# A change to a kernel

A Trainium2 kernel in raw Bass. Each change is traced through the code before it is run; then its result is given, and at the end why.

## The inputs

From the reference program:

~~~python
D_MODEL = 1024
BATCH = 1
SEQ = 256
DEPTH = 1
CHUNK = 64
Q_BLOCK = 128
EPS = 1e-6
FOX_HEADS = 4
FOX_DIM = 128
GDN_HEADS = 4
GDN_DK = 128
GDN_DV = 128
GDN_CONV = 4
SB_HEADS = 4
SB_DIM = 128
MEM_TOKENS = 256
MEM_HEADS = 4
MEM_DIM = 128
D_FF = 2816
FFN_CONV = 3
N_BRANCH = 3
FOX_W = FOX_HEADS * FOX_DIM
GDN_KW = GDN_HEADS * GDN_DK
GDN_VW = GDN_HEADS * GDN_DV
SB_W = SB_HEADS * SB_DIM
MEM_W = MEM_HEADS * MEM_DIM
IN_SPLITS = (
    FOX_W, FOX_W, FOX_W, FOX_HEADS,
    GDN_KW, GDN_KW, GDN_VW, GDN_HEADS, GDN_HEADS, GDN_VW,
    SB_W, SB_W, SB_W,
    N_BRANCH * D_MODEL,
)
N_IN = sum(IN_SPLITS)
D_MIX = D_MODEL
N_ATTN_HEADS = 8
ATTN_HEAD_DIM = 64
D_ATTN = N_ATTN_HEADS * ATTN_HEAD_DIM
D_POOL = D_MIX - D_ATTN
POOL_WINDOWS = (2, 4, 8, 16)
N_POOL_GROUPS = len(POOL_WINDOWS)
POOL_GROUP_DIM = D_POOL // N_POOL_GROUPS
D_IN = 3 * D_ATTN + D_POOL
MOBA_BLOCK = 256
MOBA_TOPK = 3
Q_CHUNK = 32
N_MEM = 256
XA_HEADS = 4
XA_HEAD_DIM = D_MODEL // XA_HEADS
def setup_inputs(seed=0):
    out = dict(first_inputs(seed))
    for name, value in second_inputs(seed + 1).items():
        if name != "x":
            out[name + "_2"] = value
    return out
def setup_inputs(seed=0):
    import zlib
    import numpy as np
    out = dict(_drawn_inputs(seed))
    spreads = {}
    factors = {'norm_mix': 3.277,
     'fox_qnorm': 8.0,
     'fox_knorm': 8.0,
     'gdn_onorm': 6.936,
     'gate_bias': 8.0,
     'norm_xq': 8.0,
     'norm_mem': 8.0,
     'mq_norm': 8.0,
     'mk_norm': 8.0,
     'norm_ffn': 12.602,
     'ffn_conv_b': 24.774,
     'ffn1_pre_g_2': 64.0,
     'ffn1_post_g_2': 64.0,
     'mix_pre_g_2': 48.081,
     'pool_scale_2': 56.432,
     'mix_post_g_2': 54.945,
     'xa_pre_g_2': 8.0,
     'mem_g_2': 6.633,
     'xa_post_g_2': 63.22,
     'ffn2_pre_g_2': 64.0,
     'ffn2_post_g_2': 64.0}
    for name, (base, spread) in spreads.items():
        noise = np.random.default_rng([zlib.crc32(name.encode()), seed]).standard_normal(out[name].shape)
        drawn = base * np.exp(spread * noise) if base else spread * noise
        out[name] = __import__('jax').numpy.asarray(drawn.astype(out[name].dtype))
    for name, factor in factors.items():
        out[name] = (out[name] * factor).astype(out[name].dtype)
    return out
~~~

## The kernel

This version passes the check below. Parts that the changes do not touch are left out, as marked.

~~~python
from contextlib import ExitStack
import numpy as np
import concourse.bass as bass
from concourse import mybir
F32 = mybir.dt.float32
F32R = mybir.dt.float32r
ALU = mybir.AluOpType
ACT = mybir.ActivationFunctionType
AX_X = mybir.AxisListType.X
P = 128
T = 256
NT = T // P
D = 1024
KD = D // P
HD = 128
NH = 4
DFF = 2816
KF = DFF // P
EPS = 1e-6
NEG = -1e30
CH = 64
RING = 3
LEAD = 2
# ... lines 24 to 32 left out
def param_columns():
    col, n = {}, 0
    for name, rows in [("norm_mix", 8), ("norm_xq", 8), ("norm_mem", 8), ("norm_ffn", 8), ("ffn1_pre_g_2", 8),
                       ("mix_pre_g_2", 8), ("xa_pre_g_2", 8), ("mem_g_2", 8), ("ffn2_pre_g_2", 8),
                       ("gdn_conv", 48), ("fox_qnorm", 1), ("fox_knorm", 1), ("gdn_onorm", 1),
                       ("mq_norm", 1), ("mk_norm", 1)]:
        col[name] = n
        n += rows
    first = n
    n = 128
    for name, rows in [("ffn_conv", 3 * 2 * KF), ("ffn_conv_b", 2 * KF), ("gate_bias", 24), ("pool_scale_2", 4)]:
        col[name] = n
        n += rows
    return col, first, n
class Plan:
# ... lines 48 to 54 stand in the diff
        self.number[(name, *args)] = self.count[engine]
        self.engine[name] = engine
    def take(self, user, banks, reader):
        self.bank_wait[user] = [r for r in dict.fromkeys(self.bank_read.get(b) for b in banks) if r]
        for b in banks:
            self.bank_read[b] = reader
def build_chunks(w):
    out = []
    def kpn(a):
        return a.rearrange("(k p) n -> p k n", p=P)
    def cols(name, c0, x, banks, evac, **k):
        out.append(dict(kind="A", srcs=[((0, 256), kpn(w[name][:, c0:c0 + 256]))], x=x, banks=banks, evac=evac, **k))
    turn = [0]
    def two_banks():
        turn[0] += 1
# ... lines 70 to 84 stand in the diff
    out.append(dict(kind="S", srcs=[((0, 8), kpn(w[win][:, GB:GB + 8])), ((8, 12), kpn(w[win][:, FF:FF + 4])),
                                    ((12, P), kpn(w[win][:, GZ:GZ + P - 12]))], x="x", banks=(2,), evac="rows"))
    for what, c0 in (("fq", FQ), ("fk", FK)):
# ... lines 88 to 90 left out
    for what, c0 in (("sq", SQ), ("sk", SK)):
# ... lines 92 to 96 left out
    for i in range(12):
        wide(win, GATES + 256 * i, "x", "add", to="gate", i=i)
    for br in BRANCHES:
        name = ("w_oa", "w_ob", "w_oc")[br]
# ... lines 101 to 121 stand in the diff
                b = 2 * (left % 4)
# ... lines 123 to 148 stand in the diff
def build_plan(chunks):
    pl = Plan()
    pl.chunks = chunks
# ... lines 152 to 158 stand in the diff
            for link_ in links:
                if i < len(link_):
                    place(link_[i])
        side[:] = [chain for chain in side if chain]
    def place(s):
        if callable(s):
            s()
        else:
            pl.add(*s)
    def drain():
        while side:
            hook()
    def split(c):
# ... lines 172 to 178 stand in the diff
        elif ch["x"] in ("x", "m1", "m2"):
# ... lines 180 to 188 stand in the diff
        if ch["kind"] in "AWOS":
            if "f" in ch:
                reader = ("cd", ch["i"]) if ch["f"] == 0 else ("ua" if ch["part"] == "up" else "ga", ch["f"], ch["i"])
            else:
                reader = end[ev]
# ... lines 194 to 210 stand in the diff
            pl.add("dve", "rows0")
        elif ev == "conv":
# ... lines 213 to 219 left out
        elif ev == "gate":
            pl.add("dve", "ga", ch["f"], ch["i"])
            late.append(("act", "fs", ch["f"], ch["i"]))
# ... lines 223 to 237 stand in the diff
                pl.add("act", "ca", i)
                pl.add("dve", "cd", i)
            rest = [("dve", "fm", f, i), ("act", "fh", f, i), ("dve", "fl", f, i)]
            if f == 0:
                late.extend([("act", "fs", f, i)] + rest)
            else:
# ... lines 244 to 261 stand in the diff
        ready[into] = ("nl", name)
    def hn(*jobs):
        links = [[("act", "hn_sq", jobs[0])]]
        for n, job in enumerate(jobs):
# ... lines 266 to 282 left out
    def attend(kind, h):
        lane = kind, h
        return [[("pe", "sc", *lane), ("dve", "sm", *lane), ("act", "ex", *lane), ("dve", "pn", *lane)],
                [("pe", "pt", *lane), ("act", "pc", *lane)],
                [("pe", "pv", *lane), ("act", "oc", *lane)] + ([] if kind == "fox" else [("dve", "ol", *lane)])]
# ... lines 288 to 291 left out
    pl.add("pool", "consts")
    pl.add("pe", "params")
# ... lines 294 to 300 stand in the diff
    for _ in range(7):
        mm(c)
# ... lines 303 to 313 left out
    for _ in range(4):
# ... lines 315 to 323 left out
    if not any(chain is b for chain in side):
        side.append(b)
    for _ in range(6):
# ... lines 327 to 330 left out
    if not any(chain is b for chain in side):
        side.append(b)
    for _ in range(2):
# ... lines 334 to 336 left out
    for _ in range(12):
# ... lines 338 to 341 left out
    drain()
    for nth, br in enumerate(BRANCHES):
# ... lines 344 to 364 left out
    ready["x"] = ("mixl",)
    pl.add("pool", "mem_load")
    mm(c)
# ... lines 368 to 381 stand in the diff
        mm(c)
        c += 1
    drain()
    side.append(hn("mq0", "mq1"))
    mm(c)
    norm_scale("mem_g_2")
# ... lines 388 to 463 stand in the diff
    assert c == n, (c, n)
    return pl
def two_blocks_kernel(nc, w, out):
    chunks = build_chunks(w)
    plan = build_plan(chunks)
    COL, n_first, n_cols = param_columns()
    with ExitStack() as fixed:
        def sb(name, shape, dt=F32, stack=fixed):
            return stack.enter_context(nc.sbuf_tensor(name, shape, dt))
# ... lines 473 to 478 left out
        ident = sb("ident", [P, P])
        ones = sb("ones", [P, P])
        cmask = sb("cmask", [P, NT, T])
        pcol = sb("pcol", [P, 3 * P])
        small = sb("small", [P, 64])
        eps = small[:, 0:1]
        ms = small[:, 32:34]
        rn = small[:, 34:36]
# ... lines 487 to 533 left out
        xs = sb("xs", [P, NT, D], stack=r2p)
        gain = sb("gain", [P, D], stack=r2p)
# ... lines 536 to 558 left out
        pin = sb("pin", [P, 4, T], stack=r5)
# ... lines 560 to 562 left out
        y5h = sb("y5h", [P, KD, T], F32R, stack=r5)
        y5l = sb("y5l", [P, KD, T], F32R, stack=r5)
        S5 = [sb(f"S5{i}", [P, 512], stack=r5) for i in range(2)]
        PT5 = [sb(f"PT5{i}", [P, 512], stack=r5) for i in range(2)]
        poolw = sb("poolw", [P, 4, P], stack=r5)
        win = sb("win", [P, 2, T], stack=r5)
# ... lines 569 to 574 stand in the diff
        def sem(name):
            return fixed.enter_context(nc.semaphore(name))
        pe_done, act_done, dve_done, pool_done = (sem(s) for s in ("pe_done", "act_done", "dve_done", "pool_done"))
        DONE = {"pe": pe_done, "act": act_done, "dve": dve_done, "pool": pool_done}
# ... lines 579 to 582 left out
        def at(name, *args):
            return plan.number[(name, *args)]
        landed, used = [], [0] * RING
        for c, ch in enumerate(chunks):
# ... lines 587 to 589 left out
        last = {ch["name"]: c for c, ch in enumerate(chunks) if ch["kind"] == "R"}
# ... lines 591 to 593 left out
        LAST_NORM = {last["ffn1_w_down_2"]: "ffn1_pre_g_2", last["w_out_2"]: "mix_pre_g_2", last["xa_wo_2"]: "xa_pre_g_2",
# ... lines 595 to 618 left out
        prow = gates[:, 0:3, 0:P]
        lev_tmp = [gates[:, 15, i * P:(i + 1) * P] for i in range(2)]
        xs1 = gates[:, 16:24, :].rearrange("p a b -> p (a b)").rearrange("p (t d) -> p t d", t=NT)
        BOTH = {"x": xhl, "m1": mhl, "m2": m2hl}
        XHL = {"x": (xh, xl), "m1": (mh, ml), "m2": (m2h, m2l), "ym": (y2h, y2l), "y5": (y5h, y5l),
# ... lines 624 to 626 left out
        NORM = {"norm_mix": (x, xh, xl), "norm_xq": (x, xh, xl), "norm_ffn": (x, xh, xl), "norm_mem": (memx, mh, ml),
# ... lines 628 to 631 left out
        def pcolumn(name, i=0):
            return pcol[:, COL[name] + i:COL[name] + i + 1]
        HN = {}
# ... lines 635 to 648 left out
        def lane(kind, h):
# ... lines 650 to 666 left out
        def _(sp):
# ... lines 668 to 683 left out
        def _(pool):
            linked = [0]
            def link(ins):
                linked[0] += 1
                ins.then_inc(pool_link, 1)
                pool.wait_ge(pool_link, linked[0])
            def select(outp, inp, pattern, base, cm, fill, op=ALU.is_ge):
                return pool.affine_select(out=outp, in_=inp, pattern=pattern, compare_op=op, fill=fill,
                                          base=base, channel_multiplier=cm)
# ... lines 693 to 731 left out
            def l_mask(t, l):
# ... lines 733 to 739 left out
                pool.tensor_tensor(gMs[l % 2][:, :, :], gM[:, :, :], lev[:, l, :].unsqueeze(1).to_broadcast([P, NH, P]),
                                   ALU.mult).then_inc(pool_done, 1)
            def mem_load():
                pool.wait_ge(dve_done, at("mixl", 3))
                pool.dma_start(memx[:, :, :], w["mem"].rearrange("(t p) d -> p t d", p=P)).then_inc(mem_in, 16)
                pool.memset(small[:, 60:61], 0.0).then_inc(pool_done, 1)
            def gain_load(i):
                if i:
                    pool.wait_ge(dve_done, at("post2", POSTS[i - 1], 1))
                else:
                    pool.wait_ge(dve_done, at("nl", "norm_ffn", 3))
                name = ("ffn1_post_g_2", "mix_post_g_2", "xa_post_g_2", "ffn2_post_g_2")[i]
                pool.dma_start(gain[:, :], w[name].to_broadcast([P, D])).then_inc(gains_in, 16)
                pool.memset(small[:, 61:62], 0.0).then_inc(pool_done, 1)
            def mem2_load():
                pool.wait_ge(dve_done, at("nd", "norm_mem", 1))
                pool.dma_start(memx[:, :, :], w["mem_2"].rearrange("(t p) d -> p t d", p=P)).then_inc(mem2_in, 16)
                pool.memset(small[:, 62:63], 0.0).then_inc(pool_done, 1)
            def pool_tables():
                pool.wait_ge(dve_done, at("nl", "mix_pre_g_2", 3))
                pool.dma_start(poolw[:, :, :], w["pool_w_2"].rearrange("(g c) d -> c g d", c=P)).then_inc(pw_in, 16)
# ... lines 761 to 769 left out
        def _(pe):
            def params():
# ... lines 772 to 778 stand in the diff
                slot, (Xh, Xl), b = c % RING, XHL[ch["x"]], ch["banks"]
                if part == 0:
# ... lines 781 to 787 stand in the diff
                if ch["kind"] in "SA":
                    if ch["kind"] == "S":
# ... lines 790 to 794 left out
                    for k in ks:
                        if k % 2 == 0 and part == 0 and c in plan.fresh and plan.fresh[c]:
                            pe.wait_ge(dve_done, at(*plan.fresh[c], k // 2))
# ... lines 798 to 808 stand in the diff
                                        skip_group_check=True)
                elif ch["kind"] == "O":
# ... lines 811 to 816 left out
                elif ch["kind"] == "V":
                    for kk in range(2 * part, 2 * part + 2):
                        k = 4 * ch["half"] + kk
                        if k % 2 == 0 and c in plan.fresh and plan.fresh[c]:
                            pe.wait_ge(dve_done, at(*plan.fresh[c], k // 2))
                        for t in range(NT):
                            for i, (v, a) in enumerate(((Xh, wh), (Xh, wl), (Xl, wh))):
# ... lines 824 to 837 stand in the diff
                pe.wait_ge(dve_done, at("nd", name, 1))
                for step in plan.bank_wait[("nt", name, j)]:
                    pe.wait_ge(DONE[plan.engine[step[0]]], at(*step))
# ... lines 841 to 847 stand in the diff
                for i in range(3):
                    ins = pe.matmul(bank(4 + i // 2)[0:4, (i % 2) * T:(i % 2 + 1) * T], ident[0:12, 4 * i:4 * i + 4], R12,
# ... lines 850 to 859 left out
            def hn_sum(job):
                dst, sq, rr, b, *_ = HN[job]
# ... lines 862 to 867 stand in the diff
                    pe.wait_ge(dve_done, at("hn_mul", HN_BEFORE[job]))
                pe.matmul(bank(b), ones[:, :], flat(sq[:]), start=True, stop=True).then_inc(pe_done, 1)
# ... lines 870 to 999 left out
            def pv(kind, h):
                s_, pt_, b, *_ = lane(kind, h)
                pe.wait_ge(act_done, at("pc", kind, h))
                if kind in ("mem", "xa", "moba", "fox"):
                    pe.wait_ge(act_done, at("copy", chunk_of({"mem": "mv", "xa": "xv1", "moba": "bv", "fox": "fv"}[kind], None)))
# ... lines 1005 to 1030 left out
                pe.matmul(bank(6)[:, 0:T], sv_[:, 0, h * HD:(h + 1) * HD], S1[:, 0:T], start=True, stop=False)
                pe.matmul(bank(6)[:, P:T], sv_[:, 1, h * HD:(h + 1) * HD], S1[:, T:T + P], start=False, stop=True).then_inc(pe_done, 1)
            def pl_mm(g):
# ... lines 1034 to 1042 stand in the diff
            linked = [0]
            def link(ins):
                linked[0] += 1
                ins.then_inc(act_link, 1)
                act.wait_ge(act_link, linked[0])
            nc.scalar.preload_act_table_set(LOG_EXP)
            def tables(phase):
                ins = nc.scalar.preload_act_table_set(LOG_EXP)
                act.activation(small[:, 59:60], eps, ACT.Copy).then_inc(act_done, 1)
            def hi(c):
# ... lines 1053 to 1055 left out
                act.activation(whi[c % RING][:, :], raw[c % RING][:, :], ACT.Copy).then_inc(act_done, 1)
            def ns(name, t):
                src, junk = NORM[name][0], (xs1 if name == "norm_mix" else xs)
# ... lines 1059 to 1064 left out
                if name in ("norm_xq", "norm_ffn", "ffn1_pre_g_2"):
                    act.wait_ge(dve_done, at("resid", LAST_ROWS[name], t))
                elif name in LAST_ROWS:
                    act.wait_ge(dve_done, at("post2", LAST_ROWS[name], t))
# ... lines 1069 to 1085 stand in the diff
                act.activation(ealog, alog, ACT.Exp)
                act.activation(EBR, GBR, ACT.Exp, scale=-1.0)
                link(act.activation(E2, W2, ACT.Abs))
                link(act.activation(E2, E2, ACT.Exp, scale=-1.0))
                act.activation(E2, E2, ACT.Ln, bias=1.0).then_inc(act_done, 1)
            def rows4():
                act.wait_ge(dve_done, at("rows3"))
                act.activation(EGC, gc[:, :], ACT.Exp)
                act.activation(ETAIL, TAIL, ACT.Exp).then_inc(act_done, 1)
            def cv_mul(c):
# ... lines 1096 to 1098 left out
                for m in range(2):
                    ins = act.activation(dst[:, 2 * (i % 2) + m, :], bank(chunks[c]["banks"][0])[:, m * T:(m + 1) * T], ACT.Copy,
                                         scale=pcolumn("gdn_conv", 3 * 12 + 2 * i + m))
# ... lines 1102 to 1113 left out
            def gzs():
# ... lines 1115 to 1117 left out
                act.activation(small[:, 59:60], eps, ACT.Copy).then_inc(act_done, 1)
            def gsig(br):
                g = gates[:, 8 * br:8 * br + 8, :]
                act.wait_ge(dve_done, at("add", chunk_of("gate", 11)))
# ... lines 1122 to 1129 left out
            def hn_r(job):
                dst, sq, rr, b, g, inv, f, gate = HN[job]
# ... lines 1132 to 1160 left out
            def ex(kind, h):
# ... lines 1162 to 1166 left out
                src = s_ if kind in ("fox", "moba") else bank(b)
                for t in range(NT):
                    ins = act.activation(s_[:, t * T:(t + 1) * T], src[:, t * T:(t + 1) * T], ACT.Exp, bias=nm[:, t:t + 1],
                                         scale=f, accum_out=rs[:, t:t + 1])
# ... lines 1171 to 1205 left out
            def z_oc(h):
                act.wait_ge(pe_done, at("z_o", h))
                act.activation(sq_[:, h, :], bank(6)[:, 0:T], ACT.Copy).then_inc(act_done, 1)
            def yh(br):
# ... lines 1210 to 1213 left out
                act.activation(ybh[br][:, :, :], (fq_, gq_, sq_)[br][:, :, :], ACT.Copy).then_inc(act_done, 1)
            def mixh(q):
                act.wait_ge(dve_done, at("mix", q))
                act.activation(xh[:, 2 * q:2 * q + 2, :], gates[:, 2 * q:2 * q + 2, :], ACT.Copy).then_inc(act_done, 1)
# ... lines 1218 to 1238 left out
                ins.then_inc(act_done, 1)
            def fh(f, i):
# ... lines 1241 to 1258 stand in the diff
            linked = [0]
            def link(ins):
                linked[0] += 1
                ins.then_inc(dve_link, 1)
                dve.wait_ge(dve_link, linked[0])
            def lo(c):
                dve.wait_ge(act_done, at("hi", c))
# ... lines 1266 to 1284 stand in the diff
                dve.tensor_copy(R12, bank(chunks[chunk_of("rows", None)]["banks"][0])[0:12, 0:T]).then_inc(dve_done, 1)
            def rows1():
# ... lines 1287 to 1290 left out
                dve.tensor_scalar(W2[:, 0, :], bank(5)[0:4, 0:T], fbias, -1.0, ALU.add, ALU.mult).then_inc(dve_done, 1)
            def rows3():
# ... lines 1293 to 1307 left out
                dve.tensor_tensor(TAIL.rearrange("h (j c) -> h j c", c=CH), gcv[:, :, CH - 1:CH].to_broadcast([4, T // CH, CH]), gcv,
                                  ALU.subtract).then_inc(dve_done, 1)
            def rows5():
                dve.wait_ge(act_done, at("rows4"))
                dve.tensor_tensor(BEGC, BETA, EGC, ALU.mult).then_inc(dve_done, 1)
# ... lines 1313 to 1323 left out
                        ins = dve.scalar_tensor_tensor(d, bank(chunks[c]["banks"][0])[:, m * T:(m + 1) * T - s],
                                                       pcolumn("gdn_conv", (3 - s) * 12 + 2 * i + m), d, ALU.mult, ALU.add)
# ... lines 1326 to 1328 left out
            def hn_mul(job):
                dst, sq, rr, b, g, inv, f, gate = HN[job]
# ... lines 1331 to 1378 left out
            def r_s(t, j):
                dve.wait_ge(pe_done, at("r_o", t, j))
                last = (j + 1) * CH - 1
# ... lines 1382 to 1410 left out
            def ol(kind, h):
# ... lines 1412 to 1438 left out
            def yl_(br):
                dve.wait_ge(act_done, at("yh", br))
                dve.tensor_tensor(ybl[br][:, :, :], (fq_, gq_, sq_)[br][:, :, :], ybh[br][:, :, :], ALU.subtract).then_inc(dve_done, 1)
# ... lines 1442 to 1447 left out
                    ins = dve.tensor_tensor(g, g, bank(ch["banks"][q]).rearrange("p (a b) -> p a b", a=2), ALU.mult)
# ... lines 1449 to 1455 left out
            def mixl(q):
                dve.wait_ge(act_done, at("mixh", q))
# ... lines 1458 to 1477 stand in the diff
                for s in (1, 2):
                    for a, c in enumerate(pair(0, i)):
                        for m in range(2):
                            d = CA[i % 2][:, a, m * T + s:(m + 1) * T]
                            ins = dve.scalar_tensor_tensor(d, bank(chunks[c]["banks"][0])[:, m * T:(m + 1) * T - s],
                                                           pcolumn("ffn_conv", (2 - s) * 2 * KF + a * KF + 2 * i + m), d,
                                                           ALU.mult, ALU.add)
# ... lines 1485 to 1487 left out
            def halves(c):
                b = chunks[c]["banks"][0]
                return banks[:, b:b + 2, :].rearrange("p m (h t) -> p m t h", h=2)
            def add(c):
                ch = chunks[c]
                dve.wait_ge(pe_done, at("mm", c, 1))
                i = 2 * ch["i"]
                if ch["to"] == "gate" and i == 0:
                    dve.wait_ge(pool_done, at("consts2"))
                dve.tensor_reduce(TO[ch["to"]][:, i:i + 2, :], halves(c), AX_X, ALU.add).then_inc(dve_done, 1)
            def ga(f, i):
# ... lines 1499 to 1502 left out
                dve.tensor_reduce(mat(CA[i % 2][:, 0, :]), halves(c), AX_X, ALU.add).then_inc(dve_done, 1)
            def ua(f, i):
                c = pair(f, i)[1]
                dve.wait_ge(pe_done, at("mm", c, 1))
                dve.tensor_reduce(mat(CA[i % 2][:, 1, :]), halves(c), AX_X, ALU.add).then_inc(dve_done, 1)
            def fm(f, i):
                dve.wait_ge(act_done, at("fs", f, i))
                dve.tensor_tensor(SG[i % 2][:, :], SG[i % 2][:, :], CA[i % 2][:, 1, :], ALU.mult).then_inc(dve_done, 1)
            def fl(f, i):
                dve.wait_ge(act_done, at("fh", f, i))
                dve.tensor_tensor(hl[:, 2 * i:2 * i + 2, :], mat(SG[i % 2]), hh[:, 2 * i:2 * i + 2, :], ALU.subtract).then_inc(dve_done, 1)
            def pl_win(g):
# ... lines 1515 to 1522 left out
                    cur = nxt
                link(dve.tensor_tensor(cur, cur, rcnt[:, g, :], ALU.mult))
# ... lines 1525 to 1531 stand in the diff
            run(dve, "dve", steps)
def kernel(**inputs):
# ... lines 1534 to 1537 left out
    col, _, n = param_columns()
    packed = np.zeros((3 * P, P), np.float32)
    for name, r in col.items():
        rows = flat.pop(name).reshape(-1, P)
# ... lines 1542 to 1553 left out
~~~

## The check

Each version is built for the chip and then run in the instruction-level simulator with its race detector on. The run must end, and the outputs must be finite and agree with the reference within bounds. A version can fail by a data race, a semaphore race, a deadlock, NaN or inf, wrong values, a read of memory that it has not written, or a refusal by the build. The simulator fills memory that was never written with NaN and refuses most reads of bytes that still belong to an earlier tile.

## Change 1, to the kernel above

~~~diff
--- before.py
+++ after.py
@@ -48,7 +48,7 @@
     def __init__(self):
         self.steps, self.number, self.engine = [], {}, {}
         self.count = {"pe": 0, "act": 0, "dve": 0, "pool": 0}
-        self.chunks, self.bank_read, self.bank_wait, self.ready, self.fresh = [], {}, {}, {}, {}
+        self.norm_base, self.chunks, self.bank_read, self.bank_wait, self.ready, self.fresh = {}, [], {}, {}, {}, {}
     def add(self, engine, name, *args):
         self.count[engine] += 1
         self.steps.append((engine, name, args))
@@ -70,15 +70,16 @@
         return (0, 1) if turn[0] % 2 else (2, 3)
     def wide(name, c0, x, evac, banks=None, **k):
         out.append(dict(kind="W", srcs=[((0, 256), kpn(w[name][:, c0:c0 + 256]))], x=x, banks=banks or two_banks(), evac=evac, **k))
-    def vals(name, c0, x, evac, **k):
-        banks = two_banks()
-        for half in range(2):
+    def vals(name, c0, x, evac, banks=None, halves=(0, 1), **k):
+        banks = banks or two_banks()
+        for half in halves:
             out.append(dict(kind="V", half=half, srcs=[((0, 512), kpn(w[name][512 * half:512 * half + 512, c0:c0 + 512]))],
                             x=x, banks=banks, evac=evac if half else None, **k))
-    def rows(name, n, x, evac):
-        for j in range(n):
-            out.append(dict(kind="R", j=j, last=j == n - 1, srcs=[((0, 1024), kpn(w[name][256 * j:256 * j + 256, :]))],
-                            x=x, banks=(4, 5, 6, 7), evac=evac if j == n - 1 else None, name=name))
+    def rows(name, n, x, evac, base, order=None):
+        for nth, j in enumerate(order or range(n)):
+            out.append(dict(kind="R", j=j, first=nth == 0, last=nth == n - 1,
+                            srcs=[((0, 1024), kpn(w[name][256 * j:256 * j + 256, :]))],
+                            x=x, banks=tuple(range(base, base + 4)), evac=evac if nth == n - 1 else None, name=name))
     win = "w_in"
     for i in range(6):
         cols(win, GQ + 256 * i, "x", (i % 2,), "conv", i=i)
@@ -101,21 +102,21 @@
         for i in range(2):
             out.append(dict(kind="O", srcs=[((0, 512), kpn(w[name][:, 512 * i:512 * i + 512]))], x="y%d" % br, br=br,
                             i=i, banks=(2 * i, 2 * i + 1), evac="gated"))
-    rows("w_out", 4, "x", "resid")
+    rows("w_out", 4, "x", "resid", 4)
     for i in range(2):
         wide("w_mkv", 256 * i, "m1", "add", to="mk", i=i)
     for i in range(2):
         wide("w_mq", 256 * i, "x", "add", to="mq", i=i)
     vals("w_mkv", 512, "m1", "vcopy", to="mv")
-    def xa_k(i):
-        wide("xa_wkv_2", 256 * i, "m2", "add", to="xk", i=i)
-    def xa_v(i):
-        vals("xa_wkv_2", 1024 + 512 * i, "m2", "vcopy", to="xv%d" % i)
+    def xa_k(i, banks=None):
+        wide("xa_wkv_2", 256 * i, "m2", "add", banks, to="xk", i=i)
+    def xa_v(i, banks=None):
+        vals("xa_wkv_2", 1024 + 512 * i, "m2", "vcopy", banks, to="xv%d" % i)
     xa_k(0)
     xa_k(1)
-    rows("w_mo", 2, "ym", "resid")
-    xa_k(2)
-    def ffn(f, gate, up, down, c_up):
+    rows("w_mo", 2, "ym", "resid", 0)
+    xa_k(2, (6, 7))
+    def ffn(f, gate, up, down, c_up, evac, base):
         for i in range(KF // 2):
             left = KF // 2 - 1 - i
             if f == 0:
@@ -123,26 +124,29 @@
                 cols(gate, 256 * i, "x", (b,), None, f=f, i=i, part="gate")
                 cols(up, c_up + 256 * i, "x", (b + 1,), "ffn", f=f, i=i, part="up")
             else:
-                b = 4 * (left % 2)
+                b = 4 * ((left + f - 1) % 2)
                 wide(gate, 256 * i, "x", "gate", (b, b + 1), f=f, i=i, part="gate")
                 wide(up, c_up + 256 * i, "x", "ffn", (b + 2, b + 3), f=f, i=i, part="up")
-        rows(down, KF // 2, "h%d" % f, "resid" if f == 0 else "post")
-    ffn(0, "w_up", "w_up", "w_down", DFF)
-    xa_k(3)
-    ffn(1, "ffn1_w_gate_2", "ffn1_w_up_2", "ffn1_w_down_2", 0)
-    xa_v(0)
+        rows(down, KF // 2, "h%d" % f, evac, base)
+    ffn(0, "w_up", "w_up", "w_down", DFF, "resid", 4)
+    xa_k(3, (2, 3))
+    ffn(1, "ffn1_w_gate_2", "ffn1_w_up_2", "ffn1_w_down_2", 0, "post", 4)
+    xa_v(0, (2, 3))
     win = "w_in_2"
-    vals(win, 1024, "x", "vcopy", to="bv")
-    for n, i in enumerate((0, 2, 1, 3)):
-        wide(win, 256 * i, "x", "add", to="qk", i=i)
+    turn[0] = 0
     for i in range(2):
         wide(win, 1536 + 256 * i, "x", "add", to="pin", i=i)
-    rows("w_out_2", 4, "y5", "post")
-    xa_v(1)
+    for i in (0, 2):
+        wide(win, 256 * i, "x", "add", to="qk", i=i)
+    vals(win, 1024, "x", "vcopy", to="bv")
+    for i in (1, 3):
+        wide(win, 256 * i, "x", "add", to="qk", i=i)
+    rows("w_out_2", 4, "y5", "post", 0, (2, 3, 0, 1))
+    xa_v(1, (4, 5))
     for i in range(4):
-        wide("xa_wq_2", 256 * i, "x", "add", to="xq", i=i)
-    rows("xa_wo_2", 4, "y5", "post")
-    ffn(2, "ffn2_w_gate_2", "ffn2_w_up_2", "ffn2_w_down_2", 0)
+        wide("xa_wq_2", 256 * i, "x", "add", ((6, 7), (0, 1), (2, 3), (0, 1))[i], to="xq", i=i)
+    rows("xa_wo_2", 4, "y5", "post", 0)
+    ffn(2, "ffn2_w_gate_2", "ffn2_w_up_2", "ffn2_w_down_2", 0, "post", 0)
     for c in out:
         c.setdefault("name", "")
     return out
@@ -152,7 +156,8 @@
     n = len(chunks)
     side, late = [], []
     ready = {f"y{br}": [("yl", br)] for br in range(3)}
-    ready["ym"] = [("ol", "mem", 2), ("ol", "mem", 3)]
+    for j in range(2):
+        ready["ym", j] = [("ol", "mem", 2 * j), ("ol", "mem", 2 * j + 1)]
     def hook():
         links = [chain.pop(0) for chain in side if chain]
         for i in range(max((len(link_) for link_ in links), default=0)):
@@ -172,7 +177,7 @@
         if c < n:
             pl.add("act", "hi", c)
             pl.add("dve", "lo", c)
-    def mm(c):
+    def mm(c, early=True, mid=()):
         ch = chunks[c]
         if ch["x"][0] == "h":
             pl.ready[c] = [("fl", int(ch["x"][1]), ch["j"])]
@@ -180,9 +185,12 @@
             pl.ready[c], pl.fresh[c] = [], ready[ch["x"]]
             if ch["kind"] != "V" or ch["half"]:
                 ready[ch["x"]] = None
+        elif ch["kind"] == "R":
+            pl.ready[c] = ready[ch["x"], ch["j"]]
         else:
             pl.ready[c] = ready[ch["x"]]
-        split(c + LEAD)
+        if early:
+            split(c + LEAD)
         ev = ch["evac"]
         end = {"conv": ("cv_add", c), "vcopy": ("copy", c), "add": ("add", c),
                "rows": ("rows0",), "gated": ("gated", c), "resid": ("resid", c), "post": ("post2", c)}
@@ -194,17 +202,25 @@
             pl.take(("mm", c, 0), ch["banks"], reader)
         elif ch["kind"] == "V" and ch["half"] == 0:
             pl.take(("mm", c, 0), ch["banks"], ("copy", c + 1))
-        elif ch["kind"] == "R" and ch["j"] == 0:
+        elif ch["kind"] == "R" and ch["first"]:
             e = c
             while not chunks[e]["last"]:
                 e += 1
-            pl.take(("mm", c, 0), ch["banks"], end[chunks[e]["evac"]][:1] + (e, 1))
+            for t in range(NT):
+                pl.take(("mm", c, t), ch["banks"][2 * t:2 * t + 2], end[chunks[e]["evac"]][:1] + (e, t))
         for s in late:
             pl.add(*s)
         late.clear()
         if ch["name"] in ("w_down", "ffn1_w_down_2", "ffn2_w_down_2") and ch["j"] == 1:
             pl.add("act", "tables", ch["name"])
         pl.add("pe", "mm", c, 0)
+        if ev == "resid":
+            pl.add("dve", "resid", c, 0)
+            norm_scale(norm_after(c), 0)
+        elif ev == "post":
+            post(c, 0)
+        for s in mid:
+            place(s)
         hook()
         pl.add("pe", "mm", c, 1)
         if ev == "rows":
@@ -223,15 +239,10 @@
         elif ev == "gated":
             pl.add("dve", "gated", c)
         elif ev == "resid":
-            for t in range(NT):
-                pl.add("dve", "resid", c, t)
+            pl.add("dve", "resid", c, 1)
+            norm_scale(norm_after(c), 1)
         elif ev == "post":
-            for t in range(NT):
-                pl.add("act", "post1", c, t)
-                pl.add("dve", "post0", c, 1 - t)
-            pl.add("act", "post_r", c)
-            for t in range(NT):
-                pl.add("dve", "post2", c, t)
+            post(c, 1)
         elif ev == "ffn":
             f, i = ch["f"], ch["i"]
             if f == 0:
@@ -244,18 +255,25 @@
                 pl.add("dve", "ua", f, i)
                 late.extend(rest)
         hook()
-    def norm(name, into="x"):
-        norm_scale(name)
-        norm_turn(name, into)
-    def norm_scale(name):
-        for t in range(NT):
+    def norm_after(c):
+        return {"w_out": "norm_xq", "w_mo": "norm_ffn", "w_down": "ffn1_pre_g_2", "ffn1_w_down_2": "mix_pre_g_2",
+                "w_out_2": "xa_pre_g_2", "xa_wo_2": "ffn2_pre_g_2", "ffn2_w_down_2": None}[chunks[c]["name"]]
+    def post(c, t):
+        pl.add("act", "post1", c, t)
+        pl.add("dve", "post0", c, t)
+        pl.add("act", "post_r", c, t)
+        pl.add("dve", "post2", c, t)
+        if norm_after(c):
+            norm_scale(norm_after(c), t)
+    def norm_scale(name, *ts):
+        for t in ts or range(NT):
             pl.add("act", "ns", name, t)
-        pl.add("act", "nr", name)
-        for t in range(NT):
+            pl.add("act", "nr", name, t)
             pl.add("dve", "nd", name, t)
-    def norm_turn(name, into="x"):
+    def norm_turn(name, base, into="x"):
+        pl.norm_base[name] = base
         for j in range(4):
-            pl.take(("nt", name, j), (j,), ("nl", name, j))
+            pl.take(("nt", name, j), (base + j,), ("nl", name, j))
             pl.add("pe", "nt", name, j)
             pl.add("act", "nh", name, j)
             pl.add("dve", "nl", name, j)
@@ -294,7 +312,7 @@
     pl.add("dve", "params_c")
     norm_scale("norm_mix")
     split(0)
-    norm_turn("norm_mix")
+    norm_turn("norm_mix", 4)
     split(1)
     pl.add("pool", "consts2")
     c = 0
@@ -368,14 +386,13 @@
     mm(c + 1)
     mm(c + 2)
     norm_scale("norm_mem")
-    side.append([[lambda: norm_turn("norm_mem", "m1")]])
+    side.append([[lambda: norm_turn("norm_mem", 0, "m1")]])
     mm(c + 3)
-    norm_scale("norm_xq")
     c += 4
     mm(c)
     mm(c + 1)
     c += 2
-    norm_turn("norm_xq")
+    norm_turn("norm_xq", 4)
     side.append(hn("mk0", "mk1"))
     pl.add("pool", "mem2_load")
     for _ in range(2):
@@ -388,76 +405,83 @@
     mm(c + 1)
     c += 2
     drain()
-    norm_turn("mem_g_2", "m2")
+    norm_turn("mem_g_2", 0, "m2")
     for lane in range(2):
         side.append(attend("mem", lane) + attend("mem", lane + 2))
     mm(c)
     mm(c + 1)
     c += 2
+    mm(c)
     drain()
-    mm(c)
     mm(c + 1)
     c += 2
-    norm_scale("norm_ffn")
     mm(c)
     c += 1
-    norm_turn("norm_ffn")
+    norm_turn("norm_ffn", 0)
     pl.add("pool", "gain_load", 0)
     for _ in range(KF + KF // 2):
         mm(c)
         c += 1
-    norm_scale("ffn1_pre_g_2")
     mm(c)
     c += 1
-    norm_turn("ffn1_pre_g_2")
+    norm_turn("ffn1_pre_g_2", 4)
     for _ in range(KF + KF // 2):
         mm(c)
         c += 1
     pl.add("pool", "gain_load", 1)
-    norm_scale("mix_pre_g_2")
     mm(c)
     mm(c + 1)
     c += 2
-    norm_turn("mix_pre_g_2")
+    norm_turn("mix_pre_g_2", 4)
     pl.add("pool", "pool_tables")
     for _ in range(4):
         mm(c)
         c += 1
     for lane in range(2):
-        side.append(sum((attend("moba", h) for h in range(lane, 8, 2)), []))
+        side.append([[]] + sum((attend("moba", h) for h in range(lane, 8, 2)), []))
+    pool_side = [[("dve", "pl_win", g)] for g in range(4)]
+    side.append(pool_side)
     for _ in range(4):
         mm(c)
         c += 1
+    while pool_side:
+        hook()
     for g in range(4):
-        pl.add("dve", "pl_win", g)
-        hook()
-    drain()
-    for g in range(4):
+        pl.take(("pl_mm", g), (2 + g % 2,), ("pl_l", g))
         pl.add("pe", "pl_mm", g)
         pl.add("act", "pl_h", g)
         pl.add("dve", "pl_l", g)
-    ready["y5"] = [("ol", "moba", 6), ("ol", "moba", 7), ("pl_l", 3)]
-    for _ in range(4):
-        mm(c)
-        c += 1
+    for j in range(2):
+        ready["y5", j] = [("ol", "moba", 4 * j + 2), ("ol", "moba", 4 * j + 3)]
+        ready["y5", 2 + j] = [("pl_l", 2 * j + 1)]
+    mm(c)
+    mm(c + 1)
+    drain()
+    mm(c + 2)
+    mm(c + 3)
+    c += 4
     pl.add("pool", "gain_load", 2)
-    norm_scale("xa_pre_g_2")
     mm(c)
     mm(c + 1)
     c += 2
-    norm_turn("xa_pre_g_2")
+    norm_turn("xa_pre_g_2", 0)
     for i in range(4):
         mm(c)
         c += 1
         if i < 2:
             side.append(attend("xa", i) + attend("xa", i + 2))
+    for j in range(4):
+        ready["y5", j] = [("ol", "xa", j)]
+    while any(("ol", "xa", 1) == s[1:] for chain in side for link_ in chain for s in link_):
+        hook()
+    mm(c)
+    mm(c + 1)
     drain()
-    ready["y5"] = [("ol", "xa", 2), ("ol", "xa", 3)]
-    for _ in range(4):
-        mm(c)
-        c += 1
+    mm(c + 2)
+    mm(c + 3)
+    c += 4
     pl.add("pool", "gain_load", 3)
-    norm("ffn2_pre_g_2")
+    norm_turn("ffn2_pre_g_2", 0)
     for _ in range(KF + KF // 2):
         mm(c)
         c += 1
@@ -569,6 +593,13 @@
         r5.close()
         r2p.close()
         dist = cmask
+        def row_banks(c, t):
+            b = chunks[c]["banks"][2 * t]
+            return banks[:, b:b + 2, :].rearrange("p a b -> p (a b)")
+        def pool_bank(g):
+            return bank(2 + g % 2)[:, 0:T]
+        def turned(name, k):
+            return bank(plan.norm_base[name] + k // 2)[:, (k % 2) * T:(k % 2 + 1) * T]
         banks = fixed.enter_context(nc.psum_tensor("banks", [P, 8, 512], F32))
         def bank(i):
             return banks[:, i, :]
@@ -772,7 +803,7 @@
                 pe.wait_ge(par_in, 16)
                 pe.wait_ge(pool_done, at("consts"))
                 for j in range(3):
-                    ins = pe.transpose(bank(4)[:, j * P:(j + 1) * P], prow[:, j, :], ident[:, :])
+                    ins = pe.transpose(bank(3)[:, j * P:(j + 1) * P], prow[:, j, :], ident[:, :])
                 ins.then_inc(pe_done, 1)
             def mm(c, part):
                 ch = chunks[c]
@@ -781,7 +812,8 @@
                     pe.wait_ge(dve_done, at("lo", c))
                     for step in plan.ready[c]:
                         pe.wait_ge(DONE[plan.engine[step[0]]], at(*step))
-                    for step in plan.bank_wait.get(("mm", c, 0), []):
+                for t in (part, 1) if ch["kind"] == "R" and part == 0 else (part,):
+                    for step in plan.bank_wait.get(("mm", c, t), []):
                         pe.wait_ge(DONE[plan.engine[step[0]]], at(*step))
                 n = width(ch)
                 wh, wl = (t[slot][:, :].rearrange("p (k n) -> p k n", n=n) for t in (whi, wlo))
@@ -798,11 +830,19 @@
                         for i, (a, v) in enumerate(((wh, Xh), (wh, Xl), (wl, Xh))):
                             ins = pe.matmul(o, a[:, k, cols_], v[:, k, :],
                                             start=(k == 0 and i == 0), stop=(k == KD - 1 and i == 2))
+                elif ch["kind"] == "W" and c in plan.fresh and plan.fresh[c]:
+                    both = BOTH[ch["x"]]
+                    for k in range(4 * part, 4 * part + 4):
+                        if k % 2 == 0:
+                            pe.wait_ge(dve_done, at(*plan.fresh[c], k // 2))
+                        for m in range(2):
+                            pe.matmul(bank(b[m]), wh[:, k, m * P:(m + 1) * P], both[:, k, :, :].rearrange("p a t -> p (a t)"),
+                                      start=(k == 0), stop=(k == KD - 1), skip_group_check=True)
+                            ins = pe.matmul(bank(b[m])[:, 0:T], wl[:, k, m * P:(m + 1) * P], Xh[:, k, :], start=False,
+                                            stop=(k == KD - 1), skip_group_check=True)
                 elif ch["kind"] == "W":
                     o, both = bank(b[part]), BOTH[ch["x"]]
                     for k in range(KD):
-                        if k % 2 == 0 and part == 0 and c in plan.fresh and plan.fresh[c]:
-                            pe.wait_ge(dve_done, at(*plan.fresh[c], k // 2))
                         pe.matmul(o, wh[:, k, part * P:(part + 1) * P], both[:, k, :, :].rearrange("p a t -> p (a t)"),
                                   start=(k == 0), stop=(k == KD - 1), skip_group_check=True)
                         ins = pe.matmul(o[:, 0:T], wl[:, k, part * P:(part + 1) * P], Xh[:, k, :], start=False, stop=(k == KD - 1),
@@ -824,14 +864,18 @@
                                 ins = pe.matmul(bank(b[t]), v[:, k, t * P:(t + 1) * P], a[:, kk, :],
                                                 start=(k == 0 and i == 0), stop=(k == KD - 1 and i == 2))
                 else:
-                    k = 2 * ch["j"] + part
                     if ch["name"] == "w_out" and part == 0:
                         pe.wait_ge(dve_done, at("mixl", ch["j"]))
-                    for t in range(NT):
-                        for nb in range(2):
-                            for i, (v, a) in enumerate(((Xh, wh), (Xh, wl), (Xl, wh))):
-                                ins = pe.matmul(bank(b[2 * t + nb]), v[:, k, t * P:(t + 1) * P], a[:, part, nb * 512:(nb + 1) * 512],
-                                                start=(k == 0 and i == 0), stop=(ch["last"] and part == 1 and i == 2))
+                    for half in range(2):
+                        t, q = (part, half) if ch["last"] else (half, part)
+                        for kk in (0, 1) if ch["last"] else (q,):
+                            k = 2 * ch["j"] + kk
+                            for nb in (q,) if ch["last"] else (0, 1):
+                                for i, (v, a) in enumerate(((Xh, wh), (Xh, wl), (Xl, wh))):
+                                    ins = pe.matmul(bank(b[2 * t + nb]), v[:, k, t * P:(t + 1) * P],
+                                                    a[:, kk, nb * 512:(nb + 1) * 512],
+                                                    start=(ch["first"] and kk == 0 and i == 0),
+                                                    stop=(ch["last"] and kk == 1 and i == 2))
                 ins.then_inc(pe_done, 1)
             def nt(name, j):
                 src = xs1 if name == "norm_mix" else xs
@@ -841,7 +885,8 @@
                 for k in range(2):
                     for t in range(NT):
                         kt = 2 * j + k
-                        ins = pe.transpose(bank(j)[:, k * T + t * P:k * T + (t + 1) * P], src[:, t, kt * P:(kt + 1) * P], ident[:, :])
+                        ins = pe.transpose(bank(plan.norm_base[name] + j)[:, k * T + t * P:k * T + (t + 1) * P],
+                                           src[:, t, kt * P:(kt + 1) * P], ident[:, :])
                 ins.then_inc(pe_done, 1)
             def rows0p():
                 pe.wait_ge(dve_done, at("rows0"))
@@ -862,6 +907,8 @@
                 pe.wait_ge(act_done, at("hn_sq", job))
                 if job == "gq0":
                     pe.wait_ge(dve_done, at("rows7"))
+                if job == "mk0":
+                    pe.wait_ge(dve_done, at("nl", "norm_xq", 3))
                 if job == "go0":
                     pe.wait_ge(dve_done, at("r_s", 1, 1))
                 elif job in HN_BEFORE:
@@ -1034,9 +1081,9 @@
                 pe.wait_ge(dve_done, at("pl_win", g))
                 if g == 0:
                     pe.wait_ge(pw_in, 16)
-                    pe.wait_ge(dve_done, at("ol", "moba", 6))
-                    pe.wait_ge(dve_done, at("ol", "moba", 7))
-                pe.matmul(bank(4 + g)[:, 0:T], poolw[:, g, :], pin[:, g, :], start=True, stop=True).then_inc(pe_done, 1)
+                for step in plan.bank_wait[("pl_mm", g)]:
+                    pe.wait_ge(DONE[plan.engine[step[0]]], at(*step))
+                pe.matmul(pool_bank(g), poolw[:, g, :], pin[:, g, :], start=True, stop=True).then_inc(pe_done, 1)
             run(pe, "pe", locals())
         @block.scalar
         def _(act):
@@ -1069,17 +1116,18 @@
                 if name in NORM_BEFORE:
                     act.wait_ge(pe_done, at("nt", NORM_BEFORE[name], 3))
                 act.activation(junk[:, t, :], src[:, t, :], ACT.Square, accum_out=ms[:, t:t + 1]).then_inc(act_done, 1)
-            def nr(name):
+            def nr(name, t):
                 act.wait_ge(pool_done, at("consts"))
-                link(act.activation(rn, ms, ACT.Ln, bias=eps, scale=1.0 / D))
-                act.activation(rn, rn, ACT.Exp, scale=-0.5).then_inc(act_done, 1)
+                link(act.activation(rn[:, t:t + 1], ms[:, t:t + 1], ACT.Ln, bias=eps, scale=1.0 / D))
+                act.activation(rn[:, t:t + 1], rn[:, t:t + 1], ACT.Exp, scale=-0.5).then_inc(act_done, 1)
             def nh(name, j):
                 act.wait_ge(pe_done, at("nt", name, j))
                 act.wait_ge(dve_done, at("params_c"))
                 gname = name
                 for k in range(2):
                     kt = 2 * j + k
-                    ins = act.activation(NORM[name][1][:, kt, :], bank(j)[:, k * T:(k + 1) * T], ACT.Copy, scale=pcolumn(gname, kt))
+                    ins = act.activation(NORM[name][1][:, kt, :], turned(name, kt), ACT.Copy,
+                                         scale=pcolumn(gname, kt))
                 ins.then_inc(act_done, 1)
             def rows2():
                 act.wait_ge(dve_done, at("rows1"))
@@ -1241,18 +1289,15 @@
                 act.wait_ge(dve_done, at("fm", f, i))
                 act.activation(hh[:, 2 * i:2 * i + 2, :], mat(SG[i % 2]), ACT.Copy).then_inc(act_done, 1)
             def post1(c, t):
-                act.wait_ge(pe_done, at("mm", c, 1))
-                if t:
-                    act.wait_ge(dve_done, at("post0", c, 1))
-                junk = XHL[chunks[c]["x"]][0][:, 4 * t:4 * t + 4, :].rearrange("p a b -> p (a b)")
-                act.activation(junk, banks[:, 4 + 2 * t:6 + 2 * t, :].rearrange("p a b -> p (a b)"), ACT.Square,
-                               accum_out=ms[:, t:t + 1]).then_inc(act_done, 1)
-            def post_r(c):
-                link(act.activation(rn, ms, ACT.Ln, bias=eps, scale=1.0 / D))
-                act.activation(rn, rn, ACT.Exp, scale=-0.5).then_inc(act_done, 1)
+                act.wait_ge(pe_done, at("mm", c, t))
+                act.wait_ge(pe_done, at("nt", LAST_NORM[c], 3))
+                act.activation(xs[:, t, :], row_banks(c, t), ACT.Square, accum_out=ms[:, t:t + 1]).then_inc(act_done, 1)
+            def post_r(c, t):
+                link(act.activation(rn[:, t:t + 1], ms[:, t:t + 1], ACT.Ln, bias=eps, scale=1.0 / D))
+                act.activation(rn[:, t:t + 1], rn[:, t:t + 1], ACT.Exp, scale=-0.5).then_inc(act_done, 1)
             def pl_h(g):
                 act.wait_ge(pe_done, at("pl_mm", g))
-                act.activation(y5h[:, 4 + g, :], bank(4 + g)[:, 0:T], ACT.Copy, scale=pcolumn("pool_scale_2", g)).then_inc(act_done, 1)
+                act.activation(y5h[:, 4 + g, :], pool_bank(g), ACT.Copy, scale=pcolumn("pool_scale_2", g)).then_inc(act_done, 1)
             run(act, "act", locals())
         @block.vector
         def _(dve):
@@ -1266,19 +1311,18 @@
                 dve.tensor_tensor(wlo[c % RING][:, :], raw[c % RING][:, :], whi[c % RING][:, :], ALU.subtract).then_inc(dve_done, 1)
             def params_c():
                 dve.wait_ge(pe_done, at("params"))
-                link(dve.tensor_copy(pcol[:, :], bank(4)[:, 0:3 * P]))
+                link(dve.tensor_copy(pcol[:, :], bank(3)[:, 0:3 * P]))
                 dve.tensor_scalar(gsc, pcolumn("fox_qnorm"), float(HD) ** -0.5, None, ALU.mult).then_inc(dve_done, 1)
             def nd(name, t):
                 dst = xs1 if name == "norm_mix" else xs
-                dve.wait_ge(act_done, at("nr", name))
+                dve.wait_ge(act_done, at("nr", name, t))
                 dve.tensor_scalar(dst[:, t, :], NORM[name][0][:, t, :], rn[:, t:t + 1], None, ALU.mult).then_inc(dve_done, 1)
             def nl(name, j):
                 dve.wait_ge(act_done, at("nh", name, j))
                 _, h_, l_ = NORM[name]
                 for k in range(2):
                     kt = 2 * j + k
-                    ins = dve.scalar_tensor_tensor(l_[:, kt, :], bank(j)[:, k * T:(k + 1) * T], pcolumn(name, kt), h_[:, kt, :],
-                                                   ALU.mult, ALU.subtract)
+                    ins = dve.scalar_tensor_tensor(l_[:, kt, :], turned(name, kt), pcolumn(name, kt), h_[:, kt, :], ALU.mult, ALU.subtract)
                 ins.then_inc(dve_done, 1)
             def rows0():
                 dve.wait_ge(pe_done, at("mm", chunk_of("rows", None), 1))
@@ -1458,20 +1502,16 @@
                 dve.tensor_tensor(xl[:, 2 * q:2 * q + 2, :], gates[:, 2 * q:2 * q + 2, :], xh[:, 2 * q:2 * q + 2, :],
                                   ALU.subtract).then_inc(dve_done, 1)
             def resid(c, t):
-                dve.wait_ge(pe_done, at("mm", c, 1))
-                dve.tensor_tensor(x[:, t, :], x[:, t, :], banks[:, 4 + 2 * t:6 + 2 * t, :].rearrange("p a b -> p (a b)"),
-                                  ALU.add).then_inc(dve_done, 1)
+                dve.wait_ge(pe_done, at("mm", c, t))
+                dve.tensor_tensor(x[:, t, :], x[:, t, :], row_banks(c, t), ALU.add).then_inc(dve_done, 1)
             def post0(c, t):
-                dve.wait_ge(pe_done, at("mm", c, 1))
-                if t == 0:
-                    dve.wait_ge(act_done, at("post1", c, 0))
+                dve.wait_ge(act_done, at("post1", c, t))
                 dve.wait_ge(pe_done, at("nt", LAST_NORM[c], 3))
                 dve.wait_ge(gains_in, 16 * (POSTS.index(c) + 1))
                 f = 0.5 if chunks[c]["name"] in ("ffn1_w_down_2", "ffn2_w_down_2") else 1.0
-                dve.scalar_tensor_tensor(xs[:, t, :], banks[:, 4 + 2 * t:6 + 2 * t, :].rearrange("p a b -> p (a b)"),
-                                         f, gain[:, :], ALU.mult, ALU.mult).then_inc(dve_done, 1)
+                dve.scalar_tensor_tensor(xs[:, t, :], row_banks(c, t), f, gain[:, :], ALU.mult, ALU.mult).then_inc(dve_done, 1)
             def post2(c, t):
-                dve.wait_ge(act_done, at("post_r", c))
+                dve.wait_ge(act_done, at("post_r", c, t))
                 dve.scalar_tensor_tensor(x[:, t, :], xs[:, t, :], rn[:, t:t + 1], x[:, t, :], ALU.mult, ALU.add).then_inc(dve_done, 1)
             def cd(i):
                 dve.wait_ge(act_done, at("ca", i))
@@ -1525,7 +1565,7 @@
                 dve.tensor_tensor(pin[:, g, :], cur, pin[:, g, :], ALU.subtract).then_inc(dve_done, 1)
             def pl_l(g):
                 dve.wait_ge(act_done, at("pl_h", g))
-                dve.scalar_tensor_tensor(y5l[:, 4 + g, :], bank(4 + g)[:, 0:T], pcolumn("pool_scale_2", g), y5h[:, 4 + g, :],
+                dve.scalar_tensor_tensor(y5l[:, 4 + g, :], pool_bank(g), pcolumn("pool_scale_2", g), y5h[:, 4 + g, :],
                                          ALU.mult, ALU.subtract).then_inc(dve_done, 1)
             steps = dict(locals())
             steps["yl"] = yl_
~~~

### Trace

1. Hunks, in order.
 - `Plan` gains `norm_base`.
 - `vals`, `xa_k`, `xa_v` take explicit banks. `rows` takes `base` and `order`.
 - Row bases: w_out 4, w_mo 0, w_down 4, ffn1 down 4, w_out_2 0 in order (2,3,0,1), xa_wo_2 0, ffn2 down 0. The ffn bank parity depends on f.
 - The w_in_2 chunks become pin0, pin1, qk0, qk2, bv, bv, qk1, qk3.
 - `ready` is keyed per row chunk for ym and y5. `take` is per t for rows.
 - resid/post(t=0) and the next norm's t=0 step sit between the two parts of the last row chunk.
 - `nr`, `post_r` work per t on `rn`, `ms`. `norm_turn` takes a base.
 - Moba lanes get an empty first link. pl_win becomes a side chain. pl_mm uses banks 2 and 3.
 - `params` moves to bank 3. A fresh W chunk splits by k. The last row chunk splits by t. `hn_sum` gains a wait for mk0. post1's junk goes to `xs`.

2. Row matmul coverage. For a chunk that is not last, `t, q = (half, part)`, kk=part, nb 0 and 1: part 0 does kk=0 for all four banks, part 1 does kk=1. For the last chunk, `t=part, q=half`, kk in (0,1), nb=(q,): part 0 fills banks base, base+1, part 1 base+2, base+3. Start fires once per bank, on the first chunk with kk=0, i=0. With order (2,3,0,1), `first` is nth==0, so j=2 starts and j=1 stops. Every k from 0 to 7 occurs once. Values hold.

3. Fresh W chunk. Part 0 does k 0..3 for m=0 and 1, part 1 k 4..7, start at k=0 in each bank. Waits on `k // 2` cover nl 0..3. The `add` evacuation waits on `at("mm", c, 1)`, so no half sum is read. `halves` reads both banks, and both are complete by then. The line of ga's wait is left out; ua's is part 1.

4. Does resid(c,0) read a bank that PE writes? It waits on `mm c 0` and reads `row_banks(c,0)`, for w_out banks 4 and 5. PE then writes 6 and 7. The banks are disjoint. For the next user, `take` stores ("resid", e, t) per bank pair, so norm_xq's nt at 4..7 waits correctly. At the first row chunk, `(part, 1)` at part 0 waits for both pairs before all four banks are written.

5. Could w_out's last chunk deadlock? Act order: ns norm_mem 0, nr, ns 1, nr, then ns norm_xq 0, nr, then nh norm_mem. PE order: mm(c,0), nt norm_mem 0..3, mm(c,1). ns norm_xq 0 may wait on nt norm_mem 3. That needs nd norm_mem 1, earlier on DVE, and readers of banks 0..3, earlier still. The four nt use four different banks and need no nh. No cycle. DVE's nd norm_xq 0 waits nr, which resolves the same way.

6. The same place as a race: ns norm_xq 0 writes junk in xs[:,0] that nt norm_mem reads. Formerly nh norm_mem 3 preceded ns on Act and gave the order; now only `if name in NORM_BEFORE: act.wait_ge(pe_done, at("nt", NORM_BEFORE[name], 3))` can. The table's definition is left out. The guard is general and its use fits one entry per norm sharing xs. This stays the least certain point; nothing printed shows the entry missing.

7. rn and ms per t. post_r(c,t) writes rn[:,t]. The prior reader nd(t) is ordered through post1's wait on `nt LAST_NORM[c] 3`, which follows nd 1. nr(name,t) follows ns, which waits post2(c,t) or resid. The read of ms after its write on Act has the same adjacency as the earlier version's second ns followed by nr. The Trainium skill's "VectorE: DVE Perf Modes" warns that a ScalarE accumulator read by the next op as its scale goes stale without a semaphore. `run`, left out, sits between the steps, so whether it waits is unseen, and the diff does not alter it.

8. xs in post. post1 writes xs[:,t] after nt; post0 waits `post1 c t` and overwrites; post2 reads; ns waits post2 and rewrites; nd follows nr. For t=1 all of it touches xs[:,1], while xs[:,0] holds the next norm's result until nt. No overlap. Both banks of one t are read by Act, then by DVE in order, so two engines never share them. The banks' stored reader is post2, after both.

9. Bank 3 for params. params_c reads it. nt norm_mix waits nd norm_mix 1, later on DVE. Banks 4..7 of norm_mix are read by nl. Chunk 0 waits nl 0..3 and rows0p waits rows0, later on DVE. Closed before anything reuses them.

10. Untracked users of banks 4..7. mk0's sum now waits nl norm_xq 3. Moba scores follow qk adds, later on DVE than nl mix_pre; the exact wait line is left out. xa_v(1) on (4,5) is behind w_out_2's j=1, which waits ol moba 6 and 7. Its Act copy comes before nh xa_pre, and xq0 waits nl, so xa scores are ordered after the copy. xq0 on (6,7) is read by its add before xa scores. xa_k(2) on (6,7) follows w_mo j=1, which waits ol mem 2 and 3.

11. Hook counts. Mem: four hooks in xa_k 0 and 1 reach ol mem 0 and 1 at hook 3, before w_mo j=0 waits on them. Moba: hook 1 empty, 2 scores, 3 transposes, 4 pv, after the bv copy, which is planned before the end hook. Heads 2,3 take hooks 5..7; heads 4,5 score at hook 8, after qk3's add is planned. y5 j=0 needs heads 0..3: ol 2 and 3. j=1 needs 6 and 7, drained before. Xa: sc 1 in xq2's middle, sc 2 at its end, sc 3 at xq3's end, each after its own xq add. ol xa 1 is issued before w_o j=0.

12. Pool path. pin0 and pin1 come first, pl_win g runs at hooks 1..4. pl_mm 0 takes bank 2 (reader add qk1), 1 bank 3, 2 bank 2 with pl_l 0, 3 bank 3 with pl_l 1. Row chunk j=2 needs y5 columns 4,5: pl_l 1; j=3: pl_l 3. w_out_2's start waits the last readers of banks 0..3, pl_l 2 and 3 among them. The removed ol moba waits served banks 4+g only; y5h[:,4+g] is separate from the heads' rows.

13. ffn banks. ffn1: left=10 gives 0, left=0 gives 0..3, rows at 4. ffn2: left=0 gives 4..7, rows at 0. w_down at 4: left 0 and 1 use 0..3. xa_k(3) and xa_v(0) on (2,3) are taken through `take`. Nothing collides.

14. Names. `norm` is removed and its one printed call is replaced. `ready["ym"]` and `ready["y5"]` are read only by R chunks, through `ready[x, j]`. w_out's x goes through the fresh branch and still waits mixl j.

15. Weighing. No fault is found in the printed lines. The riskiest new access is ns norm_xq 0 writing xs while nt norm_mem reads it, closed by the NORM_BEFORE wait if its table holds that entry. Should it fail, a data race is the likely form. The forecast is a pass.

Verdict before the run: it passes the check (chance of passing: 83 in 100).

### Result

The version passed the check.

## Why change 1 passed

A near version failed with a data race:

~~~text
RaceCondition: Single-core race (core 0)
WRITE(y5h) without proper synchronization with prior op READ(y5h) which is PE instruction #5102, but this WRITE is only synchronized with PE instructions through #5094.
Prior Instruction I-6313 :  PE Matmult out=[dt.float32@banks_set+1536:[[4096, 128], [1, 512]]] in=[dt.float32r@wlo2_set+512:[[2048, 128], [1, 512]], dt.float32r@y5h_set+640:[[2048, 128], [1, 128]]] start_tensor_calc=False stop_tensor_calc=False tile_size=(128, 128) tile_position=(0, 0) 
[cut]
~~~

From that version to this one:

~~~diff
--- before.py
+++ after.py
@@ -1291,6 +1291,6 @@
             def post1(c, t):
                 act.wait_ge(pe_done, at("mm", c, t))
-                junk = XHL[chunks[c]["x"]][0][:, 4 * t:4 * t + 4, :].rearrange("p a b -> p (a b)")
-                act.activation(junk, row_banks(c, t), ACT.Square, accum_out=ms[:, t:t + 1]).then_inc(act_done, 1)
+                act.wait_ge(pe_done, at("nt", LAST_NORM[c], 3))
+                act.activation(xs[:, t, :], row_banks(c, t), ACT.Square, accum_out=ms[:, t:t + 1]).then_inc(act_done, 1)
             def post_r(c, t):
                 link(act.activation(rn[:, t:t + 1], ms[:, t:t + 1], ACT.Ln, bias=eps, scale=1.0 / D))
~~~

The easiest break is `post1(c, 0)`, whose only wait on the row matmuls is now `at("mm", c, t)` with t = 0, while part 1 of the last row chunk still reads the stationary operand for t = 1. In this version its Square output goes to `xs[:, t, :]`, behind `act.wait_ge(pe_done, at("nt", LAST_NORM[c], 3))`, so it leaves y5h alone and comes after the transposes that read xs.

The near version wrote junk into `[:, 4 * t:4 * t + 4, :]` of the chunk's own high half, here y5h columns 0 to 3. With `order` (2, 3, 0, 1), w_out_2 ends with j = 1, so part 1 reads k = 2 and 3. The message fits: y5h offset 640 = 2·256 + 128 is k = 2, t = 1; banks offset 1536 is bank 3; wlo offset 512 is kk = 0, nb = 1. This is the eighth matmul of part 1 (3 + 3 + 2), and 5102 − 5094 = 8. The message as shown does not name the writing step, but only the lines of `post1` differ between the two versions, and `post1(c, 1)` waits for part 1, so the write is that of `post1(c, 0)`.

By the same count xa_wo_2 ends on k = 6, 7, outside columns 0 to 3. The rule comes from the message: a write needs a wait that covers every earlier read of the same bytes by another engine.

The trace in hindsight. The forecast was right. Step 8 comes nearest: it follows xs through post1, post0, post2, ns and nd, which covers the new target. It does not ask what the old target would have met. The trace never notes that part 1 still reads y5h[:, 2:4] when post1(c, 0) may run, and step 15 names another access as riskiest. Steps 6 and 15 rested on the unseen NORM_BEFORE table, step 7 on the unseen `run`, step 3 on ga's unseen wait and step 10 on an unseen score wait. The pass settles the xs ordering for the simulator's race detector; the chip is not run.

To carry over. When an evacuation is moved ahead of the second part of a matmul chunk, check every buffer it writes, scratch output included, against the operands that the remaining matmuls still read, using the reordered last chunk's real k values.
